# A change to a kernel

A Trainium2 kernel in Tile. Each change is traced through the code before it is run; then its result is given, and at the end why.

## The reference

~~~python
import numpy as np
from scipy.special import erf
def setup_inputs():
    batch, m, k, h, n = 16, 512, 768, 3072, 768
    return {
        "x": np.random.randn(batch, m, k).astype(np.float32),
        "w1": np.random.randn(k, h).astype(np.float32),
        "b1": np.random.randn(h).astype(np.float32),
        "w2": np.random.randn(h, n).astype(np.float32),
    }
def reference(x: np.ndarray, w1: np.ndarray, b1: np.ndarray,
              w2: np.ndarray) -> np.ndarray:
    y = np.matmul(x, w1) + b1
    y = 0.5 * y * (1.0 + erf(y / np.sqrt(2.0)))
    return np.matmul(y, w2).astype(np.float32)
import numpy as _np_drawn
_drawn = setup_inputs
def setup_inputs():
    _np_drawn.random.seed(137043012)
    return _drawn()
~~~

## The kernel

This version passes the check below.

~~~python
from contextlib import ExitStack
import concourse.bass as bass
import concourse.tile as tile
from concourse import bass_utils, mybir
from concourse._compat import with_exitstack
from concourse.masks import make_identity
FP32 = mybir.dt.float32
F16 = mybir.dt.float16
P = 128
ADD = mybir.AluOpType.add
SUB = mybir.AluOpType.subtract
GELU = mybir.ActivationFunctionType.Gelu
PSUM = bass.MemoryType.PSUM
B11, B21, T1, B22, T3, T2, T4 = range(7)
RAW = {B11: (0, 0), T1: (0, 1), B21: (1, 0), B22: (1, 1)}
@with_exitstack
def kernel_body(
    ctx: ExitStack,
    tc: tile.TileContext,
    x: bass.AP,
    w1: bass.AP,
    b1: bass.AP,
    w2: bass.AP,
    out: bass.AP,
):
    nc = tc.nc
    B, M, K = x.shape
    H = w1.shape[1]
    N = w2.shape[1]
    R = B * M
    SB = 1024
    RH = SB // 2
    nsb = R // SB
    KQ = K // P // 2
    NH = H // P // 2
    N2 = N // 2
    NU = RH // P
    xr = x.rearrange("b (s p) k -> p (b s) k", p=P)
    orr = out.rearrange("b (s p) n -> p (b s) n", p=P)
    w1r = w1.rearrange("(kc p) c -> p kc c", p=P)
    w2r = w2.rearrange("(hc s p) n -> p s hc n", s=2, p=P)
    NQ = NH // 2
    N4 = N2 // 2
    FQ = 2 * N4
    wp = ctx.enter_context(tc.tile_pool(name="wp", bufs=1))
    pp = ctx.enter_context(tc.tile_pool(name="pp", bufs=1, space=PSUM))
    dp = ctx.enter_context(tc.tile_pool(name="dp", bufs=1, space=bass.MemoryType.DRAM))
    w1s = [dp.tile([P, 7 * KQ * P], F16, name=f"w1s{n}") for n in range(NH)]
    w2s = {(p, q): dp.tile([P, NQ, N4], F16, name=f"w2s{p}{q}")
           for p in range(1, 8) for q in range(1, 8)}
    ONE = 2
    WB = NQ * N4
    SBUFS = NH * RH
    LB = NQ * 2 * P
    RING = 10
    PAR = 2 * RH * N2 // P
    GR = 4 * NH * RH
    XT_N, XS_N = 4 * KQ * RH, 3 * KQ * RH
    WT_N = 7 * KQ * P
    W2_N = 2 * NH * N4
    GS_N = NH * P
    o_pw = 2 * GR
    o_wt = o_pw + 3 * 1024
    o_tmp = o_wt + 3 * WT_N
    o_x0 = o_tmp + 8 * RH
    o_x1 = o_x0 + W2_N + 2 * GS_N + W2_N
    o_w2 = o_x1 + XT_N + XS_N
    o_ring = o_wt + 2 * WT_N
    o_sum = o_ring + RING * WB
    o_lev = o_sum + 2 * SBUFS
    o_par = o_lev + 8 * LB
    assert XT_N + XS_N <= o_x1 - o_x0 and 2 * GS_N + PAR <= XT_N and W2_N <= XS_N
    assert 2 * XT_N + XS_N + 2 * WT_N + 3 * K <= GR
    arena = wp.tile([P, max(o_w2 + 4 * W2_N, o_par + 4 * PAR)], F16, name="arena")
    def cut(off, n, pattern=None, **dims):
        ap = arena[:, off:off + n]
        return ap.rearrange(pattern, **dims) if pattern else ap
    def halves(off):
        return [cut(off + h * (GR // 2), GR // 2, "p (c a r) -> p c a r", c=NH, a=2)
                for h in range(2)]
    Gs = [halves(0), halves(GR)]
    def g_of(sb):
        return Gs[min(sb, 1)]
    def xt_at(off):
        return cut(off, XT_N, "p (a c r) -> p a c r", a=2, c=2 * KQ)
    def xs_at(off):
        return [cut(off + k * (XS_N // 3), XS_N // 3, "p (c r) -> p c r", c=KQ)
                for k in range(3)]
    XTs = {0: xt_at(o_x0), 1: xt_at(o_x1)}
    XSs = {0: xs_at(o_x0 + XT_N), 1: xs_at(o_x1 + XT_N)}
    for sb in range(2, nsb):
        XTs[sb] = xt_at(sb % 2 * XT_N)
        XSs[sb] = xs_at(2 * XT_N)
    def wt_at(off):
        return cut(off, WT_N)
    def w1_raw(wt):
        return wt[:, 0:4 * KQ * P].rearrange("p (k c) -> p k c", c=2 * P)
    def w1_op(wt, slot):
        raw = wt[:, 0:4 * KQ * P].rearrange("p (a k b c) -> p a b k c", a=2, k=KQ, b=2)
        if slot in RAW:
            return raw[:, RAW[slot][0], RAW[slot][1]]
        return wt[:, slot * KQ * P:(slot + 1) * KQ * P].rearrange("p (k c) -> p k c", c=P)
    o_wt2 = 2 * XT_N + XS_N
    wt_own = [wt_at(o_wt + k * WT_N) for k in range(3)]
    W2P = 2 * W2_N
    o_far = [o_w2 + W2P, o_w2 + W2P + WT_N, o_w2 + W2P + 2 * WT_N, o_w2 + W2P - WT_N]
    slots = dict(enumerate([wt_at(o_wt + k * WT_N) for k in range(3)] + [wt_at(o) for o in o_far]))
    slots.update({7: slots[0], 8: slots[1], 9: slots[2], 10: slots[3], 11: slots[4]})
    wt_late = [wt_at(o_wt2), wt_at(o_wt2 + WT_N)] + wt_own[:2]
    wt_far = [wt_at(o_lev + 8 * RH + k * WT_N) for k in range(3)]
    assert 8 * RH + 3 * WT_N <= 8 * LB
    xh_late = [cut(o_wt2 + 2 * WT_N + k * K, K) for k in range(3)]
    pws = [cut(o_pw + k * 1024, 1024).bitcast(FP32) for k in range(3)]
    ring = [cut(o_ring + k * WB, WB, "p (c n) -> p c n", c=NQ) for k in range(RING)]
    GA, GB = [cut(o_sum + k * SBUFS, SBUFS, "p (c r) -> p c r", c=NH) for k in range(2)]
    lev = [[cut(o_lev + (4 * b + k) * LB, LB, "p (c r) -> p c r", c=NQ) for k in range(4)]
           for b in range(2)]
    lev0 = [cut(o_par + PAR + k * LB, LB, "p (c r) -> p c r", c=NQ) for k in range(4)]
    par = [cut(o_par + k * PAR, PAR).bitcast(FP32).rearrange(
        "p (r t h n) -> p r t h n", r=2, t=2, h=2) for k in range(4)]
    def tmp_at(off):
        return cut(off, 4 * RH).bitcast(FP32).rearrange("p (a r) -> p a r", a=2)
    tmps = [tmp_at(o_par + 3 * k * PAR) for k in range(2)]
    tmps0 = [tmp_at(o_lev + 4 * k * RH) for k in range(2)]
    tmps1 = [tmp_at(o_tmp + 4 * k * RH) for k in range(2)]
    o_stage = o_wt + PAR
    stage = [cut(o_stage + k * WB, WB, "p (c n) -> p c n", c=NQ)
             for k in range((o_x0 - o_stage) // WB)]
    w2rows = [cut(o_w2 + k * W2P, W2P, "p (c n) -> p c n", c=NH) for k in range(2)]
    w2v = {}
    for k, pair in enumerate(((B11, T3), (B21, B22))):
        for m, slot in enumerate(pair):
            w2v[slot] = w2rows[k][:, :, m * N2:(m + 1) * N2].rearrange("p c (h n) -> p h c n", h=2)
    for slot, off in ((T2, o_x0), (T1, o_x0 + W2_N + 2 * GS_N), (T4, o_x1 + XT_N)):
        w2v[slot] = cut(off, W2_N, "p (h c n) -> p h c n", h=2, c=NH)
    GS = [cut(o, GS_N, "p (c r) -> p c r", c=NH)
          for o in (o_x0 + W2_N, o_x0 + W2_N + GS_N, o_x1, o_x1 + GS_N)]
    osbs = [[cut(o + a * 2 * N, 2 * N).bitcast(FP32) for a in range(2)]
            for o in (o_wt, o_x1 + 2 * GS_N)]
    par02, par04, par1, par4 = [cut(o, PAR).bitcast(FP32).rearrange(
        "p (r t h n) -> p r t h n", r=2, t=2, h=2)
        for o in (o_wt, o_x1, 2 * XT_N, o_x1 + 2 * GS_N)]
    par11 = cut(o_w2, W2P).bitcast(FP32).rearrange("p (c n) -> p c n", c=NH)[:, 0:8, 0:N4].rearrange(
        "p (r t h) n -> p r t h n", r=2, t=2)
    osbs1 = [[cut(XT_N + 6 * N + k % 2 * 2 * N2, 2 * N2).bitcast(FP32),
              cut(XT_N + k % 3 * 2 * N, 2 * N).bitcast(FP32)] for k in range(NU)]
    def strip(h, a, c, r):
        return Gs[0][h][:, c:c + NQ, a, r:r + 2 * P]
    def wb_at(off):
        return cut(off, WB, "p (c n) -> p c n", c=NQ)
    S = [strip(0, a, c, r) for r in (0, 2 * P) for c in (0, NQ) for a in range(2)]
    hyb_lev = [[S[0], S[1], Gs[0][1][:, 0:NQ, 0, 2 * P:RH], S[2]],
               [S[3], S[4], Gs[0][1][:, 0:NQ, 1, 2 * P:RH], S[6]],
               [S[5], S[7], S[0], S[1]],
               [S[2], S[3], S[4], S[6]],
               [S[5], S[0], S[7], S[2]]]
    spare = stage + [wb_at(2 * XT_N + o) for o in
                     (PAR, PAR + WB, XT_N, XT_N + WB)]
    xh_mid = [cut(2 * XT_N + XT_N + 2 * WB + k * K, K) for k in (2, 3, 4, 0, 1)]
    assert XT_N + 2 * WB + 5 * K == GR // 2
    w4 = {7: stage[6], 5: stage[4], 6: stage[5], 4: wb_at(o_x0 + W2_N)}
    hyb_w = [{7: stage[3], 5: stage[0], 6: stage[1], 4: stage[2]}, w4, w4,
             {7: stage[0], 5: stage[1], 6: stage[2], 4: stage[3]},
             {7: stage[6], 5: stage[4], 6: stage[5], 4: stage[1]}]
    b1t = wp.tile([P, 2 * NH], FP32, name="b1t")
    ident = wp.tile([P, P], F16, name="ident")
    bX = [pp.tile([P, 512], FP32, name=f"bX{k}") for k in range(2)]
    bY = [pp.tile([P, 512], FP32, name=f"bY{k}") for k in range(2)]
    bZ = pp.tile([P, 512], FP32, name="bZ")
    bW = pp.tile([P, 512], FP32, name="bW")
    bT = [pp.tile([P, 2 * KQ, P], F16, name=f"bT{k}") for k in range(2)]
    with tc.manual_schedule():
        soon, queue, late, slow = [], [], [], []
        def tt(o, a, b, op):
            nc.vector.tensor_tensor(out=o, in0=a, in1=b, op=op)
        def later(n, f, q=None):
            (queue if q is None else q).append((70 + n * 0.52, f))
        def sums(ns):
            for q in (soon, queue):
                while q and ns >= q[0][0] * 0.6:
                    ns -= q[0][0]
                    q.pop(0)[1]()
        def flush(q):
            while q:
                q.pop(0)[1]()
        wts = {}
        def hi_of(n):
            sb, k = divmod(n, NH)
            return k if sb < ONE else k // 2 + NQ * (k % 2)
        def load_wt(n):
            hi = hi_of(n)
            if n >= NH:
                sb, k = divmod(n, NH)
                wts[n] = wt_far[k - 4] if 4 <= k < 7 else wt_late[(sb + 2 + k - 7 * (k > 6)) % 4]
                nc.sync.dma_start(out=wts[n], in_=w1s[hi][:])
                return
            wts[n] = slots[n]
            nc.gpsimd.dma_start(out=w1_raw(wts[n]), in_=w1r[:, :, 2 * hi * P:2 * (hi + 1) * P])
        def keep(n):
            nc.sync.dma_start(out=w1s[hi_of(n)][:], in_=wts[n])
        def prep_wt(n, ks=()):
            o = {s: w1_op(wts[n], s) for s in range(7)}
            early = ((T3, B22, T1, SUB), (T2, T3, B11, ADD), (T4, B21, T2, SUB), (T1, T1, B11, SUB))
            usual = ((T3, B22, T1, SUB), (T1, T1, B11, SUB), (T2, B22, T1, SUB), (T4, B21, T2, SUB))
            for d, a, b, op in [early[k] for k in ks] if ks else usual:
                later(KQ * P, lambda d=d, a=a, b=b, op=op: tt(o[d], o[a], o[b], op), soon)
        def load_w2(k, c0, c1):
            nc.gpsimd.dma_start(out=w2rows[k][:, c0:c1, :], in_=w2r[:, k, c0:c1, :])
        W2C = 3
        def prep_w2(d, c, q):
            a, b = {T1: (T3, B11), T2: (B22, T1), T3: (B22, T3), T4: (B21, T2)}[d]
            o = [w2v[s][:, :, c:c + W2C, :] for s in (d, a, b)]
            later(2 * W2C * N4, lambda: tt(*o, SUB), q)
        SLOT = {1: B11, 2: B21, 3: B22, 4: T4, 5: T1, 6: T2, 7: T3}
        puts, raws, LAG = [], [], [2]
        def quarters(p):
            w = w2v[SLOT[p]]
            return w[:, 0, 0:NQ, :], w[:, 1, 0:NQ, :], w[:, 0, NQ:NH, :], w[:, 1, NQ:NH, :]
        def split_w2(p, t, q=None, ns=(7, 5, 6, 4)):
            b11, b12, b21, b22 = quarters(p)
            def put(q, src, eng=nc.sync):
                eng.dma_start(out=w2s[p, q][:], in_=src)
            t = {n: spare[k] for n, k in zip((7, 5, 6, 4), t)}
            for n, a, b in ((7, b22, b12), (5, b12, b11), (6, b22, t[5]), (4, b21, t[6])):
                def f(n=n, a=a, b=b):
                    tt(t[n], a, b, SUB)
                    puts.append([LAG[0], lambda eng: put(n, t[n], eng)])
                if n in ns:
                    later(WB, f, slow if q is None else q)
        def load_w2s(m, qs):
            for q in qs:
                nc.sync.dma_start(out=hyb_w[m][q], in_=w2s[HYBRID[m][1], q][:])
        def raw_w2(p):
            b11, _, b21, b22 = quarters(p)
            for n, b in ((1, b11), (2, b21), (3, b22)):
                raws.append(lambda p=p, n=n, b=b: nc.sync.dma_start(out=w2s[p, n][:], in_=b))
        ORDER = (1, 6, 2, 7, 5, 4, 3)
        w2_order = [(ORDER[0], q) for q in (1, 2, 5, 6)]
        for i in range(1, 8):
            for d, q in ((0, 1), (1, 7), (0, 5), (1, 3), (0, 6), (1, 4), (0, 2)):
                if 0 <= i - d < 7:
                    w2_order.append((ORDER[i - d], q))
        w2_at = {pq: n for n, pq in enumerate(w2_order)}
        def ring_of(sb, n):
            return ring[((sb - ONE) * 49 + n) % RING]
        def load_ring(sb, n):
            if n < 49 and sb < nsb:
                nc.sync.dma_start(out=ring_of(sb, n), in_=w2s[w2_order[n]][:])
        xhs = {}
        def xh_of(sb, t):
            if sb < ONE:
                return cut(sb * GR + GR // 2 + t * K, K)
            return xh_mid[t % 5 if t < 5 else t - 5] if sb == ONE else xh_late[t % 3]
        def load_x(sb, t):
            xhs[t] = xh_of(sb, t)
            nc.gpsimd.dma_start(out=xhs[t], in_=xr[:, sb * 8 + t, :])
        def xT_of(sb, t):
            return XTs[sb][:, t // NU, :, (t % NU) * P:(t % NU + 1) * P]
        def transpose_dma(sb, t):
            nc.sync.dma_start_transpose(out=xT_of(sb, t), in_=xhs[t])
        def copy_halves(out, in_):
            for c in (slice(0, KQ), slice(KQ, 2 * KQ)):
                nc.scalar.copy(out=out[:, c, :], in_=in_[:, c, :])
        def transpose_pe(sb, t, copy=nc.scalar.copy):
            for kc in range(2 * KQ):
                nc.tensor.transpose(out=bT[t % 2][:, kc, :], in_=xhs[t][:, kc * P:(kc + 1) * P],
                                    identity=ident[:])
            copy(out=xT_of(sb, t), in_=bT[t % 2][:])
        def blocks(sb):
            XT = XTs[sb]
            return [XT[:, a, c:c + KQ, :] for a in range(2) for c in (0, KQ)]
        def x_sums(sb, q, r=slice(0, RH), ks=range(4)):
            A11, A12, A21, A22 = [a[:, :, r] for a in blocks(sb)]
            S1, S2, S4 = [a[:, :, r] for a in XSs[sb]]
            n = KQ * len(range(RH)[r])
            ops = ((S1, A21, A22, ADD), (S2, S1, A11, SUB), (A21, A11, A21, SUB), (S4, A12, S2, SUB))
            for k in ks:
                later(n, lambda k=k: tt(*ops[k]), q)
        def g_sum(k, U, c0=0, c1=NH, q=None):
            G1, G2 = g_of(U // NU)
            r = slice(U % NU * P, (U % NU + 1) * P)
            g11, g21 = G1[:, c0:c1, 0, r], G1[:, c0:c1, 1, r]
            g12, g22 = G2[:, c0:c1, 0, r], G2[:, c0:c1, 1, r]
            s = [t[:, c0:c1, :] for t in GS]
            a, b, op = ((g21, g22, ADD), (s[0], g11, SUB), (g11, g21, SUB), (g12, s[1], SUB))[k]
            later((c1 - c0) * P, lambda: tt(s[k], a, b, op), q)
        G1, G2 = Gs[1]
        OPERAND = {1: G1[:, :, 0, :], 2: G2[:, :, 0, :], 3: GB, 4: G2[:, :, 1, :],
                   5: GA, 6: GB, 7: G1[:, :, 1, :]}
        HYBRID = ((0, 2), (0, 4), (1, 4), (1, 1), (1, 2))
        def operand(sb, p):
            return OPERAND[p] if sb else Gs[0][1][:, :, p // 4, :]
        def half_sums(c, ks=(0, 1, 2)):
            g11, g21, g22 = G1[:, c, 0, :], G1[:, c, 1, :], G2[:, c, 1, :]
            n = len(range(NH)[c]) * RH
            for k in ks:
                o, a, b, op = ((GA[:, c, :], g21, g22, ADD), (GB[:, c, :], GA[:, c, :], g11, SUB),
                               (g21, g11, g21, SUB))[k]
                later(n, lambda o=o, a=a, b=b, op=op: tt(o, a, b, op))
        def s4_sum(r, h):
            c, rr = slice(h * NQ, (h + 1) * NQ), slice(r * 2 * P, (r + 1) * 2 * P)
            later(NQ * 2 * P, lambda: tt(GB[:, c, rr], G2[:, c, 0, rr], GB[:, c, rr], SUB))
        def lev_of(i):
            return lev[(i - 1) % 2] if i else lev0
        def lev_sums(i, c0=0, c1=NQ, ks=(0, 1, 2, 3), q=None, m=None):
            A = OPERAND[ORDER[i]] if m is None else operand(*HYBRID[m])
            levs = None if m is None else hyb_lev[m]
            a11, a12 = A[:, c0:c1, 0:2 * P], A[:, NQ + c0:NQ + c1, 0:2 * P]
            a21, a22 = A[:, c0:c1, 2 * P:RH], A[:, NQ + c0:NQ + c1, 2 * P:RH]
            s = [t[:, c0:c1, :] for t in (lev_of(i) if levs is None else levs)]
            for k in ks:
                a, b, op = ((a21, a22, ADD), (s[0], a11, SUB), (a11, a21, SUB),
                            (a12, s[1], SUB))[k]
                later((c1 - c0) * 2 * P, lambda k=k, a=a, b=b, op=op: tt(s[k], a, b, op), q)
        class Unit1:
            F = RH
            C = KQ
            def __init__(self, g, sb, k):
                self.g, self.sb, self.k = g, sb, k
                self.hi = hi_of(sb * NH + k)
                self.wt = wts[k if sb < ONE else sb * NH + k]
                self.G = g_of(sb)
                self.XS = XSs[sb]
            def mm(self, p, dst, first, c0, c1):
                A11, A12, A21, A22 = blocks(self.sb)
                a, slot = {1: (A11, B11), 2: (A12, B21), 3: (self.XS[2], B22), 4: (A22, T4),
                           5: (self.XS[0], T1), 6: (self.XS[1], T2), 7: (A21, T3)}[p]
                for c in range(c0, c1):
                    nc.tensor.matmul(out=dst[:, 0:RH], lhsT=w1_op(self.wt, slot)[:, c, :],
                                     rhs=a[:, c, :], start=first and c == 0,
                                     stop=c == self.C - 1, skip_group_check=True)
            def alloc(self):
                self.tmp = (tmps1 if self.sb < ONE else
                            tmps0 if self.sb > ONE and self.k < 4 else tmps)[self.g % 2]
            def c12(self):
                return self.tmp[:, 0, :]
            def c22(self):
                return self.tmp[:, 1, :]
            def right_done(self):
                hi = self.hi
                nc.scalar.activation(out=self.G[1][:, hi, :, :], in_=self.tmp, func=GELU,
                                     bias=b1t[:, 2 * hi + 1:2 * hi + 2])
            def left_done(self, row, bank):
                hi = self.hi
                nc.scalar.activation(out=self.G[0][:, hi, row, :], in_=bank[:, 0:RH], func=GELU,
                                     bias=b1t[:, 2 * hi:2 * hi + 1])
        class Unit2:
            F = N2
            C = NH
            def __init__(self, g, sb, u):
                self.g, self.sb, self.u = g, sb, u
                self.lean = sb > 0
                self.o = osbs1[u - NU] if self.lean else osbs[u % 2]
            def mm(self, p, dst, first, c0, c1):
                if p in (2, 4) or self.lean and p == 1:
                    return
                r = slice(self.u * P, (self.u + 1) * P)
                G1, G2 = g_of(self.sb)
                w = w2v[SLOT[p]]
                for c in range(c0, c1):
                    a = {1: G1[:, c, 0, r], 3: GS[3][:, c, :], 5: GS[0][:, c, :], 6: GS[1][:, c, :],
                         7: GS[2][:, c, :]}[p]
                    nc.tensor.matmul(out=dst[:, 0:N2], lhsT=a, rhs=w[:, :, c, :],
                                     start=first and c == 0, stop=c == self.C - 1,
                                     skip_group_check=True)
            def alloc(self):
                pass
            def rows(self, o):
                return o[:, self.u // 2, self.u % 2].rearrange("p h n -> p (h n)")
            def c12(self):
                return self.o[0] if self.lean else self.o[0][:, N2:N]
            def c22(self):
                return self.o[1][:, N2:N]
            def right_done(self):
                nc.gpsimd.dma_start(out=orr[:, self.sb * 8 + self.u, N2:N], in_=self.o[0]) if self.lean else \
                    nc.sync.dma_start(out=orr[:, self.sb * 8 + self.u, :], in_=self.o[0])
            def left_done(self, row, bank):
                if self.lean and row == 0:
                    return
                if self.lean:
                    tt(self.o[1][:, 0:N2], bank[:, 0:N2], self.rows(par4), ADD)
                else:
                    nc.scalar.copy(out=self.o[row][:, 0:N2], in_=bank[:, 0:N2])
                if row == 1:
                    eng = nc.gpsimd if self.lean else nc.sync
                    eng.dma_start(out=orr[:, self.sb * 8 + NU + self.u, :], in_=self.o[1])
        units3 = {}
        class Unit3:
            F = FQ
            C = 2 * NQ
            def __init__(self, g, sb, i):
                self.g, self.sb, self.i = g, sb, i
                self.p = ORDER[i]
                units3[self.p] = self
                add, dst = {1: (None, 0), 6: (0, 1), 2: (0, 0), 7: (1, 2), 5: (None, 3),
                            3: (1, 1), 4: (2, 0)}[self.p]
                self.add = None if add is None else par[add]
                self.dst = par[dst]
                self.alloc = lambda: None
            def mm(self, q, dst, first, c0, c1, ts=(0, 1)):
                A = OPERAND[self.p]
                s = lev_of(self.i)
                n = w2_at[self.p, q]
                w = ring_of(self.sb, n)
                for c in range(NQ):
                    for t in ts:
                        r = slice(t * P, (t + 1) * P)
                        rr = slice((2 + t) * P, (3 + t) * P)
                        a = {1: A[:, c, r], 2: A[:, NQ + c, r], 4: A[:, NQ + c, rr],
                             3: s[3][:, c, r], 5: s[0][:, c, r], 6: s[1][:, c, r],
                             7: s[2][:, c, r]}[q]
                        nc.tensor.matmul(out=dst[:, t * N4:(t + 1) * N4], lhsT=a,
                                         rhs=w[:, c, :],
                                         start=first and c == 0 and t == ts[0],
                                         stop=c == NQ - 1, skip_group_check=True)
                load_ring(self.sb, n + RING)
            def last(self, banks):
                for t in range(2):
                    self.mm(4, banks[t], True, 0, self.C, (t,))
                    o = self.dst[:, 1, t, 0, :]
                    tt(o, banks[t][:, t * N4:(t + 1) * N4], o, ADD)
                    (nc.sync, nc.scalar)[t].dma_start(out=orr[:, self.sb * 8 + 2 + t, N2:N2 + N4], in_=o)
            def quarter(self, o, r, h):
                return o[:, r, :, h, :]
            def bank(self, b):
                return b[:, 0:FQ].rearrange("p (t n) -> p t n", t=2)
            def c12(self):
                return self.quarter(self.dst, 0, 1)
            def c22(self):
                return self.quarter(self.dst, 1, 1)
            def right_done(self):
                pass
            def store(self, r):
                bottom, right = {2: (0, 0), 3: (0, 1), 4: (1, 0), 5: (1, 1)}[self.p]
                s0 = self.sb * 8 + bottom * NU + 2 * r
                eng = nc.sync if self.sb + 1 == nsb and self.p != 2 else nc.gpsimd
                eng.dma_start(out=orr[:, s0:s0 + 2, right * N2:(right + 1) * N2],
                              in_=self.dst[:, r].rearrange("p t h n -> p t (h n)"))
            def store_quarter(self, r, h):
                s0 = self.sb * 8 + 2 * r
                c0 = N2 + h * N4
                nc.sync.dma_start(out=orr[:, s0:s0 + 2, c0:c0 + N4], in_=self.dst[:, r, :, h, :])
            @property
            def ends(self):
                return self.sb + 1 == nsb and self.p == ORDER[-1]
            def left_done(self, row, bank):
                o = self.quarter(self.dst, row, 0)
                if self.add is None:
                    nc.scalar.copy(out=o, in_=self.bank(bank))
                else:
                    nc.vector.tensor_tensor(out=o, in0=self.bank(bank),
                                            in1=self.quarter(self.add, row, 0), op=ADD)
                if row == 1:
                    self.finish()
            def finish(self):
                if not self.ends and self.p in (2, 3, 4):
                    self.store(0)
                    self.store(1)
                if self.p == 5:
                    for r in range(2):
                        later(2 * N2, lambda r=r: tt(par[1][:, r], par[1][:, r], par[3][:, r],
                                                     ADD), soon)
            def c22_sum(self, r):
                tt(par[3][:, r], par[2][:, r], par[3][:, r], ADD)
                self.store(r)
        class UnitH(Unit3):
            def __init__(self, g, sb, m):
                self.g, (self.sb, self.p) = g, HYBRID[m]
                self.lev, self.w = hyb_lev[m], dict(hyb_w[m])
                b11, _, b21, b22 = quarters(self.p)
                self.w.update({1: b11, 2: b21, 3: b22})
                self.add = par1 if self.sb and self.p == 2 else None
                self.dst = {(0, 2): par02, (0, 4): par04, (1, 1): par1, (1, 4): par4,
                            (1, 2): par11}[self.sb, self.p]
                self.alloc = lambda: None
            def mm(self, q, dst, first, c0, c1):
                A, s = operand(self.sb, self.p), self.lev
                for c in range(NQ):
                    for t in range(2):
                        r = slice(t * P, (t + 1) * P)
                        rr = slice((2 + t) * P, (3 + t) * P)
                        a = {1: A[:, c, r], 2: A[:, NQ + c, r], 4: A[:, NQ + c, rr],
                             3: s[3][:, c, r], 5: s[0][:, c, r], 6: s[1][:, c, r],
                             7: s[2][:, c, r]}[q]
                        nc.tensor.matmul(out=dst[:, t * N4:(t + 1) * N4], lhsT=a,
                                         rhs=self.w[q][:, c, :],
                                         start=first and c == 0 and t == 0,
                                         stop=c == NQ - 1, skip_group_check=True)
            def finish(self):
                if self.sb and self.p != 2:
                    return
                for n in range(NU):
                    o = orr[:, self.sb * 8 + self.p // 4 * NU + n, 0:N2].rearrange(
                        "p (h n) -> p h n", h=2)
                    d = self.dst[:, n // 2, n % 2]
                    if self.sb:
                        nc.gpsimd.dma_start(out=o, in_=d)
                    else:
                        nc.gpsimd.dma_start(out=o, in_=d, accum_op=ADD)
        def p1(u, c0, c1):
            u.mm(1, bX[u.g % 2], True, c0, c1)
        def copy_xy(u):
            if isinstance(u, Unit2) and u.lean:
                nc.scalar.copy(out=bY[u.g % 2][:, 0:u.F], in_=u.rows(par1))
                return
            nc.scalar.copy(out=bY[u.g % 2][:, 0:u.F], in_=bX[u.g % 2][:, 0:u.F])
        def add_c22(u):
            w = u.pw[0]
            if isinstance(u, Unit3):
                nc.vector.tensor_tensor(out=u.c22(), in0=u.bank(bY[u.g % 2]), in1=u.bank(w), op=ADD)
            else:
                nc.vector.tensor_tensor(out=u.c22(), in0=bY[u.g % 2][:, 0:u.F],
                                        in1=w[:, 0:u.F], op=ADD)
        def p7(u):
            u.mm(7, bY[u.g % 2], False, 0, u.C)
            add_c22(u)
            if isinstance(u, Unit3) and u.ends:
                u.store_quarter(1, 1)
                u.left_done(1, bY[u.g % 2])
        def p5(u):
            u.mm(5, bW, True, 0, u.C)
            w = pws[u.g % 2]
            nc.scalar.copy(out=w[:, 0:u.F], in_=bW[:, 0:u.F])
            u.pw = [w, w]
            if isinstance(u, Unit3) and u.add is not None:
                u.pw[0] = pws[2]
                nc.vector.tensor_tensor(out=u.bank(u.pw[0]), in0=u.bank(bW),
                                        in1=u.quarter(u.add, 1, 1), op=ADD)
        def p3(u):
            u.mm(3, bZ, False, 0, u.C)
            w = u.pw[1]
            if isinstance(u, Unit3):
                nc.vector.tensor_tensor(out=u.c12(), in0=u.bank(bZ), in1=u.bank(w), op=ADD)
                if u.ends:
                    u.store(0)
            else:
                nc.vector.tensor_tensor(out=u.c12(), in0=bZ[:, 0:u.F], in1=w[:, 0:u.F], op=ADD)
        def p4(u):
            if isinstance(u, Unit3) and u.ends:
                u.last(bX)
                return
            u.mm(4, bY[u.g % 2], False, 0, u.C)
            u.left_done(1, bY[u.g % 2])
        def p6(u):
            u.mm(6, bY[u.g % 2], False, 0, u.C)
            on_act = isinstance(u, Unit3) or isinstance(u, Unit2) or (isinstance(u, Unit1) and u.sb >= ONE and u.g % 2)
            if isinstance(u, Unit3) and u.add is not None:
                nc.vector.tensor_tensor(out=u.bank(bZ), in0=u.bank(bY[u.g % 2]),
                                        in1=u.quarter(u.add, 0, 1), op=ADD)
            elif on_act:
                nc.scalar.copy(out=bZ[:, 0:u.F], in_=bY[u.g % 2][:, 0:u.F])
            else:
                nc.vector.tensor_copy(out=bZ[:, 0:u.F], in_=bY[u.g % 2][:, 0:u.F])
        def p2(u):
            u.mm(2, bX[u.g % 2], False, 0, u.C)
            u.alloc()
            u.left_done(0, bX[u.g % 2])
        def period(i, j, fill):
            if isinstance(j, Unit1) and isinstance(i, Unit3):
                p1(i, 0, i.C)
                copy_xy(i)
                p7(j)
                fill(1)
                p3(j)
                j.right_done()
                p2(i)
                fill(2)
                p5(i)
                fill(3)
                p4(j)
                fill(4)
                p6(i)
                fill(5)
                fill(6)
                return
            if i:
                p1(i, 0, i.C)
                copy_xy(i)
            lean = isinstance(j, Unit2) and j.lean and isinstance(i, Unit2)
            if lean:
                p5(i)
            if j:
                p7(j)
            fill(1)
            if i and not lean:
                p5(i)
            fill(2)
            if j:
                p3(j)
            fill(3)
            if i:
                p6(i)
            if j:
                j.right_done()
            fill(4)
            if j:
                p4(j)
            fill(5)
            if i:
                p2(i)
            fill(6)
        xf = cut(GR, 8 * K).bitcast(FP32).rearrange("p (t k) -> p t k", t=4)
        wf = cut(GR + 8 * K, 8 * KQ * P).bitcast(FP32).rearrange("p (k c) -> p k c", c=2 * P)
        bf = cut(GR + 8 * K + 8 * KQ * P, 2 * P).bitcast(FP32)[0:2 * NH, :]
        idf = cut(GR + 8 * K + 8 * KQ * P + 2 * P, 2 * P).bitcast(FP32)
        assert 8 * K + 8 * KQ * P + 4 * P <= GR // 2
        for t in range(4):
            nc.sync.dma_start(out=xf[:, t, :], in_=xr[:, t, :])
        wts[0] = slots[0]
        for half in range(2):
            r = slice(half * KQ, (half + 1) * KQ)
            nc.sync.dma_start(out=wf[:, r, :], in_=w1r[:, r, 0:2 * P])
        nc.scalar.dma_start(out=bf, in_=b1.rearrange("(hc p) -> hc p", p=P))
        zero = XTs[1][:, 0]
        nc.vector.memset(zero[:, 0, :], 0.0)
        nc.scalar.activation(out=zero[:, 1, 0:1], in_=zero[:, 0, 0:1], func=GELU)
        make_identity(nc, ident[:])
        make_identity(nc, idf)
        nc.gpsimd.tensor_copy(out=xh_of(0, 4)[:, 0:1], in_=xf[:, 0, 0:1])
        load_wt(1)
        for t in range(4, 8):
            load_x(0, t)
        for n in range(2, 4):
            load_wt(n)
        def spin(n):
            for k in range(n):
                nc.tensor.matmul(out=(bX[1], bY[1])[k % 2][:], lhsT=zero[:, 0, 0:P], rhs=zero[:, 0, :],
                                 start=True, stop=True, skip_group_check=True)
        spin(9)
        for t in range(4):
            xhs[t] = xh_of(0, t)
            nc.vector.tensor_copy(out=xhs[t], in_=xf[:, t, :])
            transpose_pe(0, t, copy_halves if t == 3 else nc.scalar.copy)
            if t == 0:
                nc.tensor.transpose(out=bW[:, 0:2 * NH], in_=bf, identity=idf[0:2 * NH, 0:2 * NH])
                nc.scalar.copy(out=b1t[:], in_=bW[:, 0:2 * NH])
            spin(2)
        for r, c in ((slice(0, KQ), slice(0, P)), (slice(0, KQ), slice(P, 2 * P)),
                     (slice(KQ, 2 * KQ), slice(0, 2 * P))):
            nc.vector.tensor_copy(out=w1_raw(wts[0])[:, r, c], in_=wf[:, r, c])
        banks = {(0, 0): (bX[0], bY[0]), (1, 0): (bX[1], bY[1]),
                 (0, 1): (bW, bZ), (1, 1): (bX[1], bY[1])}
        def plain(n, row, side, half, r=slice(0, RH)):
            slot = ((B11, T1), (B21, B22))[half][side]
            for c in range(KQ):
                nc.tensor.matmul(out=banks[n, row][side][:, r], lhsT=w1_op(wts[n], slot)[:, c, :],
                                 rhs=blocks(0)[2 * row + half][:, c, r],
                                 start=half == 0 and c == 0 and r.start == 0,
                                 stop=half == 1 and c == KQ - 1, skip_group_check=True)
        def plain_done(n, row, side):
            nc.scalar.activation(out=Gs[0][side][:, n, row, :], in_=banks[n, row][side][:, 0:RH],
                                 func=GELU, bias=b1t[:, 2 * n + side:2 * n + side + 1])
        top, bottom = slice(0, 2 * P), slice(2 * P, RH)
        prep_wt(0, range(3))
        flush(soon)
        for half in range(2):
            for side in range(2):
                plain(0, 0, side, half)
        for side in range(2):
            plain_done(0, 0, side)
        prep_wt(1, range(3))
        flush(soon)
        plain(1, 0, 0, 0)
        transpose_pe(0, 4)
        plain(1, 0, 0, 1)
        plain_done(1, 0, 0)
        transpose_pe(0, 5, nc.vector.tensor_copy)
        plain(1, 0, 1, 0)
        transpose_pe(0, 6)
        plain(1, 0, 1, 1)
        plain_done(1, 0, 1)
        plain(0, 1, 0, 0, top)
        plain(0, 1, 1, 0, top)
        transpose_pe(0, 7, nc.vector.tensor_copy)
        plain(0, 1, 0, 1, top)
        plain(0, 1, 1, 1, top)
        for side in range(2):
            for half in range(2):
                plain(1, 1, side, half, top)
        x_sums(0, soon, top, (0, 1))
        x_sums(0, soon, bottom, (0, 1))
        flush(soon)
        for side in range(2):
            for half in range(2):
                plain(0, 1, side, half, bottom)
            plain_done(0, 1, side)
        plain(1, 1, 0, 0, bottom)
        plain(1, 1, 0, 1, bottom)
        plain_done(1, 1, 0)
        plain(1, 1, 1, 0, bottom)
        prep_wt(2)
        last = [soon.pop()]
        for k in (2, 3):
            for r in (top, bottom):
                x_sums(0, soon, r, (k,))
        flush(soon)
        soon += last
        seq = ([(0, k) for k in range(7)] +
               [(1, 0), (1, 1), (1, 2), (0, 7), (1, 3), (0, 8), (1, 4), (0, 9), (1, 6), (0, 10), (0, 11),
                (1, 5), (1, 10), (1, 11), (1, 7), (1, 8), (1, 9)])
        at = {u: n for n, u in enumerate(seq)}
        over = {7: 0, 8: 1, 9: 2, 10: 3, 11: 4}
        def load_next_x(sb, ts):
            for t in ts:
                load_x(sb, t)
        w2_at_pos = {8: (0, 0, 2), 9: (0, 2, 4), 11: (0, 4, 6), 13: (0, 6, 8),
                     at[1, 6] + 1: (0, 8, 10), at[1, 6] + 2: (0, 10, 12),
                     at[1, 5] + 1: (1, 7, 12), at[1, 10] + 1: (1, 0, 3), at[1, 11] + 1: (1, 3, 7)}
        def loads_a(pos):
            if pos == 0:
                load_wt(4)
                load_next_x(1, (0, 4, 1, 5))
                load_wt(5)
                load_next_x(1, (2, 6, 3, 7))
                load_wt(6)
            for n in range(7, NH):
                if pos == at[1, over[n]] + 1:
                    load_wt(n)
            if pos in w2_at_pos:
                load_w2(*w2_at_pos[pos])
        X1_PE = (3, 7)
        X1_AT = ((5, 2), (6, 1))
        KEEP = {at[1, 0]: range(7), at[0, 7] + 1: (7,), at[0, 8]: (8,), at[0, 9]: (9,), at[0, 10]: (10,), at[0, 11]: (11,)}
        def transposes_a(pos):
            for t in (pos - 1, pos + 3):
                if t not in X1_PE:
                    transpose_dma(1, t)
        def fill_a(pos, slot):
            if pos == 2 and slot == 1:
                plain(1, 1, 1, 1, bottom)
                plain_done(1, 1, 1)
            if (pos, slot) in X1_AT:
                transpose_pe(1, X1_PE[X1_AT.index((pos, slot))])
            if pos == at[1, 0] - 1 and slot == 2:
                x_sums(1, soon, slice(RH // 2, RH), (0, 1))
            if slot == (1 if pos < at[1, 0] else 4) and pos + 1 < len(seq) and seq[pos + 1][0] == 0:
                prep_wt(seq[pos + 1][1])
            if slot == 4:
                if pos in (3, 4):
                    prep_wt(pos - 3, (3,))
                for m, c in ((21, 9), (22, 0), (23, 3), (23, 6)):
                    if pos == m:
                        prep_w2(T2, c, queue)
                        prep_w2(T3, c, late if m == 23 else queue)
                if pos == 23:
                    for c in range(0, NH, W2C):
                        prep_w2(T4, c, late)
            if slot == 1:
                if pos == at[1, 0] - 2:
                    x_sums(1, soon, slice(0, RH // 2), (0, 1))
                if pos == at[1, 0]:
                    x_sums(1, soon, ks=(2, 3))
                if pos == at[0, NH - 1] + 2:
                    for c in range(0, NH, W2C):
                        prep_w2(T1, c, queue)
                    for k in (0, 1):
                        g_sum(k, 0)
            if pos > at[0, NH - 1]:
                if slot in (1, 4):
                    sums((0, 1100, 0, 0, 1500)[slot])
            elif slot in (1, 2, 4, 5):
                sums((0, 600, 300, 0, 600, 300)[slot])
            if slot == 5:
                loads_a(pos)
                if pos < 5:
                    transposes_a(pos)
                for n in KEEP.get(pos, ()):
                    keep(n)
            if slot == 6:
                flush(soon)
        def fill_mm1(sb, k, slot):
            n = sb * NH + k
            if sb > ONE and k in (0, 1) and slot == 2:
                units3[5].c22_sum(k)
            if slot == 1:
                if k in (6, 10):
                    lev_sums(0, *((0, 3) if k == 6 else (3, 5)), q=soon)
                elif k >= 3 and k % 2 == 1:
                    m = (k - 3) // 2
                    half_sums(slice(m, m + NQ + 1, NQ), (0, 1, 2) if m < 4 else (0, 1))
                    if k == 9:
                        lev_sums(1, 0, 3)
                        lev_sums(2, 0, 3)
                sums(500)
            if slot == 4:
                sums(1500)
            if slot == 5:
                sums(500)
            if slot == 3 and sb + 1 < nsb:
                if 1 <= k < 9:
                    load_x(sb + 1, k - 1)
                if 3 <= k < 11:
                    transpose_dma(sb + 1, k - 3)
            if slot == 5:
                for m in {0: (3, 4), 1: (5, 6, 7), 2: (8,), 3: (9,), 4: (10,), 8: (11,)}.get(k, ()):
                    if sb * NH + m not in wts:
                        load_wt(sb * NH + m)
                if k >= 3:
                    for m in range(2 * (k - 3), min(2 * (k - 2), RING)):
                        load_ring(sb, m)
            if slot == 6:
                flush(soon)
        def drain(slot, n=0, eng=nc.sync, wait=True):
            for f in puts:
                f[0] -= 1
            while puts and not (wait and puts[0][0] > 0):
                puts.pop(0)[1](eng)
            for f in raws[:n]:
                f()
            del raws[:n]
        def fill_mm2_one(sb, U, slot):
            if slot == 1:
                flush(queue)
                g_sum(2, U, q=soon)
                if U == 0:
                    g_sum(3, U, q=soon)
                flush(soon)
                if U == 0:
                    for p in (1, 2, 3, 5, 6, 7, 4):
                        raw_w2(p)
                    w4 = (6, 4, 5, 3)
                    split_w2(4, w4, ns=(5, 6, 4))
                    split_w2(1, (0, 1, 2, 6))
                    split_w2(2, (3, 0, 1, 2))
                    split_w2(4, w4, ns=(7,))
            drain(slot, 2 if U == 0 and slot > 1 else 0)
            if slot == 2:
                soon.extend(late)
                late.clear()
                if U + 1 < NU:
                    g_sum(0, U + 1, q=soon)
            if slot == 3 and U > 0:
                g_sum(3, U, q=soon)
            if slot == 4 and U + 1 < NU:
                g_sum(1, U + 1, q=soon)
            if U + 2 == NU and slot == 5:
                lev_sums(None, m=0, ks=(0, 1, 3))
            if U + 1 == NU and slot == 4:
                lev_sums(None, m=0, ks=(2,))
            if slot > 1:
                sums(1200)
            if slow and (U and slot > 1 or slot > 4):
                slow.pop(0)[1]()
                if slow and slot == 6:
                    slow.pop(0)[1]()
            if slot == 6 and U + 1 == NU:
                flush(slow)
                flush(queue)
        def fill_hyb(sb, m, slot):
            drain(slot, int(slot > 1))
            if m == 0 and slot == 1:
                load_w2s(1, (4,))
                lev_sums(None, m=1)
            if m == 0 and slot == 6:
                lev_sums(None, m=2)
            if m == 2 and slot == 1:
                load_w2s(3, (5, 6, 7, 4))
                lev_sums(None, m=3, ks=(0, 1, 2))
            if m == 2 and slot == 4:
                lev_sums(None, m=3, ks=(3,))
            if m == 3 and slot == 1:
                load_w2s(4, (5, 6, 7))
                lev_sums(None, m=4, ks=(0, 1, 2))
            if m == 3 and slot == 4:
                lev_sums(None, m=4, ks=(3,))
            if m == 4 and slot == 1:
                load_w2s(4, (4,))
            if m == 2 and slot == 5:
                for p in (6, 7):
                    split_w2(p, (7, 8, 9, 10))
            if slow and (m == 2 or slot in (1, 4, 6)):
                slow.pop(0)[1]()
            if m == 4 and slot == 2:
                for k in (0, 1):
                    g_sum(k, NU)
            if slot > 0:
                sums(1200)
            if slot == 6:
                flush(queue)
                if m == 2:
                    load_next_x(2, range(5))
                if m == 4:
                    for t in range(3):
                        transpose_dma(2, t)
                    load_next_x(2, range(5, 8))
                    for t in range(3, 5):
                        transpose_dma(2, t)
        def fill_lean(sb, k, slot):
            U = NU + k
            drain(slot)
            if slot == 1:
                flush(queue)
                g_sum(2, U, q=soon)
                flush(soon)
            if slot == 2 and k + 1 < NU:
                g_sum(0, U + 1, q=soon)
            if slot == 3:
                g_sum(3, U, q=soon)
            if slot == 4 and k + 1 < NU:
                g_sum(1, U + 1, q=soon)
            if k == 0 and slot == 4:
                LAG[0] = 3
                for p in (5, 3):
                    split_w2(p, (0, 2, 3, 5))
            if slot > 1:
                sums(1200)
            if slow and slot in (2, 5):
                slow.pop(0)[1]()
            if k == 1 and slot == 2:
                for n in range(2):
                    load_wt(2 * NH + n)
            if k == 0 and slot == 6:
                for t in range(5, 8):
                    transpose_dma(2, t)
            if k == 3 and slot == 3:
                x_sums(2, soon)
            if k == 3 and slot == 5:
                for n in (2, 3):
                    load_wt(2 * NH + n)
            if slot == 6 and k == NU - 1:
                flush(soon)
                flush(queue)
                flush(slow)
                drain(slot, wait=False)
        def fill_mm2_two(sb, k, slot):
            if k == 0:
                if slot == 1:
                    lev_sums(0, NQ - 1, NQ, (0, 1), soon)
                    flush(soon)
                    lev_sums(0, NQ - 1, NQ, (2, 3), soon)
                    half_sums(slice(NQ - 1, NQ), (0, 1))
                    lev_sums(1, 3, NQ - 1)
                if slot == 6:
                    flush(queue)
                    half_sums(slice(NH - 1, NH), (0, 1))
                    lev_sums(1, NQ - 1, NQ)
                    flush(queue)
                    lev_sums(2, 3, NQ)
                    for m in (NQ - 2, NQ - 1):
                        half_sums(slice(m, m + NQ + 1, NQ), (2,))
            elif slot == 1:
                if k in (2, 3, 4, 5):
                    lev_sums(k + 1)
                if k == 4:
                    s4_sum(1, 1)
                    s4_sum(0, 1)
            if k == 1 and slot == 4:
                s4_sum(1, 0)
                s4_sum(0, 0)
            if k == 1 and slot < 4:
                sums(300)
            elif k > 0 or slot > 1:
                sums(1200)
            if slot == 6 and k > 0:
                flush(queue)
            if k == 6:
                if slot == 1:
                    flush(soon)
                if sb + 1 == nsb and slot in (1, 2):
                    units3[5].c22_sum(slot - 1)
            if sb + 1 < nsb:
                if k in (0, 5, 6) and slot == 6:
                    load_wt((sb + 1) * NH + max(k - 4, 0))
                if k == 6 and slot == 1:
                    x_sums(sb + 1, queue)
        units = [(Unit1, sb, k) for sb, k in seq]
        units += [(Unit2, 0, k) for k in range(NU)]
        units += [(UnitH, 1, m) for m in range(len(HYBRID))]
        units += [(Unit2, 1, k) for k in range(NU)]
        for sb in range(ONE, nsb):
            units += [(Unit1, sb, k) for k in range(NH)]
            units += [(Unit3, sb, k) for k in range(7)]
        prev = None
        for g, (kind, sb, k) in enumerate(units):
            if g < 2:
                loads_a(g)
                if g:
                    transposes_a(g)
                continue
            cur = kind(g, sb, k)
            if g < len(seq):
                period(cur, prev, lambda slot: fill_a(g, slot))
            else:
                f = {Unit1: fill_mm1, Unit2: fill_lean if sb else fill_mm2_one, UnitH: fill_hyb,
                     Unit3: fill_mm2_two}[kind]
                period(cur, prev, lambda slot: f(sb, k, slot))
            prev = cur
        period(None, prev, lambda slot: None)
_INS = ['x', 'w1', 'b1', 'w2']
_OUTS = [((16, 512, 768), 'float32')]
def kernel(**inputs):
    import numpy as _np
    import concourse.bacc as _bacc
    import concourse.tile as _tile
    from concourse import mybir as _mybir
    from concourse.bass_utils import run_bass_kernel_spmd as _run
    nc = _bacc.Bacc("TRN2", target_bir_lowering=False, num_devices=1)
    arrays, args = {}, []
    for name in _INS:
        a = _np.ascontiguousarray(inputs[name])
        if a.dtype.kind in "iu":
            a = a.astype(_np.int64)
        arrays[f"in_{name}_dram"] = a
        args.append(nc.dram_tensor(f"in_{name}_dram", a.shape, _mybir.dt.from_np(a.dtype), kind="ExternalInput").ap())
    for i, (shape, dtype) in enumerate(_OUTS):
        dt = _mybir.dt.from_np(_np.dtype(dtype))
        args.append(nc.dram_tensor(f"out_{i}_dram", shape, dt, kind="ExternalOutput").ap())
    with _tile.TileContext(nc) as tc:
        kernel_body(tc, *args)
    r = _run(nc, [arrays], core_ids=[0])
    got = tuple(r.results[0][f"out_{i}_dram"] for i in range(len(_OUTS)))
    return got[0]
~~~

## The check

Each version is built for the chip and then run in the instruction-level simulator with its race detector on. The run must end, and the outputs must be finite and agree with the reference within bounds. A version can fail by a data race, a semaphore race, a deadlock, NaN or inf, wrong values, a read of memory that it has not written, or a refusal by the build. The simulator fills memory that was never written with NaN and refuses most reads of bytes that still belong to an earlier tile. Tile gives a tile its slot at its first write; tiles of one tag take their slots in the order in which the code first writes them, while other ready work may be reordered; a deadlock over slots is found when the kernel is built. The race detector takes semaphore waits and drains, with what follows from them, as order. Queue order serves between TensorE's matmuls and transposes, except in the row-tile case below; on another engine it does not order a compute instruction's write after an earlier compute instruction's read, whatever the distance. It also counts as data races, when nothing orders them, two engines on one PSUM bank and 32-partition quadrant, reads included; two matmuls from different row tiles of one tiling mode into one bank and quadrant; and two Pool instructions in which different Q7 cores both read or both write the same 16 partitions, the cores being counted from each operand's start partition. A wait on an engine's compute instruction covers its earlier compute instructions. Most reads of SBUF or PSUM bytes last written under another tensor's name are refused, padding included.

## Change 1, to the kernel above

~~~diff
--- before.py
+++ after.py
@@ -159,9 +159,9 @@
     xh_mid = [cut(2 * XT_N + XT_N + 2 * WB + k * K, K) for k in (2, 3, 4, 0, 1)]
     assert XT_N + 2 * WB + 5 * K == GR // 2
     w4 = {7: stage[6], 5: stage[4], 6: stage[5], 4: wb_at(o_x0 + W2_N)}
-    hyb_w = [{7: stage[3], 5: stage[0], 6: stage[1], 4: stage[2]}, w4, w4,
-             {7: stage[0], 5: stage[1], 6: stage[2], 4: stage[3]},
-             {7: stage[6], 5: stage[4], 6: stage[5], 4: stage[1]}]
+    wp2 = {7: stage[3], 5: stage[0], 6: stage[1], 4: stage[2]}
+    wp1 = {7: wb_at(o_wt), 5: wb_at(o_x0 + W2_N + WB), 6: stage[4], 4: wb_at(o_wt + WB)}
+    hyb_w = [wp2, w4, w4, wp1, wp2]
     b1t = wp.tile([P, 2 * NH], FP32, name="b1t")
     ident = wp.tile([P, P], F16, name="ident")
     bX = [pp.tile([P, 512], FP32, name=f"bX{k}") for k in range(2)]
@@ -823,7 +823,7 @@
                     split_w2(1, (0, 1, 2, 6))
                     split_w2(2, (3, 0, 1, 2))
                     split_w2(4, w4, ns=(7,))
-            drain(slot, 2 if U == 0 and slot > 1 else 0)
+            drain(slot, 3 if U == 0 and slot > 1 else int(U + 1 == NU))
             if slot == 2:
                 soon.extend(late)
                 late.clear()
@@ -847,27 +847,29 @@
                 flush(slow)
                 flush(queue)
         def fill_hyb(sb, m, slot):
-            drain(slot, int(slot > 1))
+            drain(slot)
             if m == 0 and slot == 1:
                 load_w2s(1, (4,))
                 lev_sums(None, m=1)
             if m == 0 and slot == 6:
                 lev_sums(None, m=2)
+            if m == 1 and slot == 1:
+                load_w2s(3, (5,))
             if m == 2 and slot == 1:
-                load_w2s(3, (5, 6, 7, 4))
                 lev_sums(None, m=3, ks=(0, 1, 2))
+            if m == 2 and slot == 3:
+                load_w2s(3, (6,))
+            if m == 2 and slot == 6:
+                load_w2s(3, (7, 4))
             if m == 2 and slot == 4:
                 lev_sums(None, m=3, ks=(3,))
             if m == 3 and slot == 1:
-                load_w2s(4, (5, 6, 7))
                 lev_sums(None, m=4, ks=(0, 1, 2))
             if m == 3 and slot == 4:
                 lev_sums(None, m=4, ks=(3,))
-            if m == 4 and slot == 1:
-                load_w2s(4, (4,))
             if m == 2 and slot == 5:
-                for p in (6, 7):
-                    split_w2(p, (7, 8, 9, 10))
+                split_w2(6, (7, 8, 9, 10))
+                split_w2(7, (5, 6, 7, 8))
             if slow and (m == 2 or slot in (1, 4, 6)):
                 slow.pop(0)[1]()
             if m == 4 and slot == 2:
@@ -900,8 +902,8 @@
                 g_sum(1, U + 1, q=soon)
             if k == 0 and slot == 4:
                 LAG[0] = 3
-                for p in (5, 3):
-                    split_w2(p, (0, 2, 3, 5))
+                split_w2(5, (4, 0, 1, 3))
+                split_w2(3, (2, 5, 6, 4))
             if slot > 1:
                 sums(1200)
             if slow and slot in (2, 5):
~~~

### Trace

1. Hunks in order.
- `hyb_w`: m0 and m4 share `wp2` (stage 3, 0, 1, 2). m3 uses `wp1`, with two blocks at `o_wt`, one at `o_x0 + W2_N + WB`, and `stage[4]`.
- `fill_mm2_one`: raws go 3 per slot at U=0, then 1 per slot at U=3.
- `fill_hyb`: no raws are drained there; the loads for m3 are spread over m1 and m2; the loads for m4 are removed; `split_w2(7)` goes to spares 5, 6, 7, 8.
- `fill_lean`: the spares of splits 5 and 3 change.

No PSUM bank, pool tag or hand-written semaphore changes. The only memories touched are `arena` slices and the DRAM tiles `w2s`.

2. Addresses, in f16 elements per partition. WB=1152, PAR=3072, `o_wt`=52224, `o_x0`=64384, `o_x1`=76672, `o_w2`=87424. `stage[k]` = 55296+1152k for k=0..6 (stage 4 = 59904, stage 6 ends at 63360). Spares 7..10 start at 15360, 16512, 18432, 19584. GS[0] = 68992..70528, GS[1] = 70528..72064, T1 weights from 72064. `wp1`: 7 = 52224..53376, 4 = 53376..54528, 5 = 70144..71296, 6 = 59904..61056. All are in range. Every operand stays an SBUF f16 slice of shape [128, 6, 192], as before, so each remains legal for matmul, tensor_tensor and DMA.

3. Are all raw blocks written, and from finished sources? There are 21 raws in p order 1, 2, 3, 5, 6, 7, 4. U=0 slots 2..6 take 15: one p per slot, for p = 1, 2, 3, 5, 6. T1 (p5) and T2 (p6) were queued with `prep_w2(..., queue)`, and U=0 slot 1 runs `flush(queue)`, so both are complete before slots 5 and 6. U=3 slots 1..6 take the remaining 6, for p7 and p4. Those need the `late` items (T3 at c=6, all of T4). They move to `soon` at U=0 slot 2, and U=1 slot 1 runs `flush(soon)` at the latest. The count is exact and nothing is left for `fill_hyb`, whose `drain(slot)` with n=0 is therefore sufficient.

4. Are stages 0..3 filled with p=2 by m0? Slow order is 4:5, 4:6, 4:4, then 1:7, 1:5, 1:6, 1:4, then 2:7, 2:5, 2:6, 2:4, then 4:7. U=0 pops one at slot 5 and two at slot 6. U=1 pops 1:7 (slot 2), 1:5, 1:6, 1:4 (slot 5), then 2:7 and 2:5 (slot 6). U=2 pops 2:6, 2:4 and 4:7 at slots 2..4. Stage 0 held 1:7, computed at U1 slot 2 and put to DRAM two drains later at slot 4, before 2:5 overwrites it at slot 6. Stage 6 held 1:4 from U1 slot 5, put at U2 slot 1, overwritten at U2 slot 4. All four p=1 blocks are in DRAM by U2 slot 1, so every `load_w2s(3, ...)` reads written bytes.

5. Do stages 0..3 survive until m4 ends, with the reload gone? `period` runs p1, p5, p6, p2 of a unit in its own period and p7, p3, p4 in the next. m4's last read of `wp2` is p4, stage 2, in lean period k=0 between `fill(4)` and `fill(5)`. Writers in m0..m4: `par02` ends at 55296, exactly where stage 0 begins; the `wp1` blocks avoid 55296..59904; splits 6 and 7 use spares 5..10. At lean k=0 slot 4 the new splits are only appended, since pops need `slot in (2, 5)`. The slot 5 pop comes after p4 and writes stage 4. This closes by order of code.

6. Is `stage[4]` loaded with 1:6 too early? m1 and m2 both read it as w4[5]. m2's p5 is issued between `fill(1)` and `fill(2)` of period 2; the load is at slot 3. m3's p6 reads it in period 3 before `fill(4)`. Nothing writes it before lean k=0 slot 5.

7. Block 5 at 70144 straddles GS[0] and GS[1]. The load is at m1 slot 1. Unit2 U=3 read GS[0] and GS[1] in its p5 and p6, inside its own period. The next writers are `g_sum(0/1, NU)` at m4 slot 2, while m3's p5 read the block in period 3. w4[4] (68992..70144) ends exactly where this block starts, so m2's late p4 in period 3 still sees its own data.

8. Blocks 7 and 4 at `o_wt` overlay `par02`. That is m0's result, whose last use is `finish` under p4(m0) in period 1, an accumulating DMA. The loads come at m2 slot 6, later in the code. Is the DMA's completion respected? The WAR edge lies on one tile, `arena`, and Tile makes it a semaphore wait. m3 reads the blocks in period 4 (p7 and p4). The next writer at `o_wt` is `load_wt(26)` at lean k=3 slot 5, so this closes.

9. Split 7 into stages 5 and 6, which are w4[6] and w4[7]. The slow list gets eight items at m2 slot 5. Pops: 6:7 at m2 s5, 6:5 at s6, 6:6 at m3 s1, 6:4 at s4, 7:7 (stage 5) at m3 s6, 7:5 (stage 6) at m4 s1, 7:6 (spare 7) at s4, 7:4 (spare 8) at s6. m2's p6 (stage 5) ran in period 2; its p7 (stage 6) at the head of period 3. Spares 7 and 8 held 6:7 and 6:5, put by m3 s1 and s2; 6:6 read spare 8 at m3 s1, before 7:4 rewrites it. The T3 sources share `w2rows[0]` with `par11`, but `0:N4` in fp32 covers only the first 384 f16 of each row, the B11 half. T3 is intact, and B11's raws left at U=0.

10. Lean splits, LAG 3. 5:7 stage 4 at k0 s5; 5:5 stage 0 at k1 s2; 5:6 stage 1 at k1 s5; 5:4 stage 3 at k2 s2; 3:7 stage 2 at k2 s5; 3:5 stage 5 at k3 s2; 3:6 stage 6 at k3 s5; 3:4 stage 4 in the final flush. `load_wt(27)` at k3 s5 covers 54912..57600, that is stages 0 and 1. Their puts fell at k1 s5 and k2 s2, and the last read of stage 1 (by 5:4) at k2 s2. Stage 4's first content is put at k1 s2. The slow list was empty on entry (eight pops by m4 s6), so the pop dates hold. `drain(slot, wait=False)` sends the rest before the ring loads.

11. DRAM coverage: splits 1..7 each supply q 4..7 and raws supply q 1..3, so all 49 tiles are written before Unit3. Waits for the moved DMAs come from Tile's tracking; the Trainium skill's DMA page says a dependent DMA must wait on the first one's completion semaphore, and no new access bypasses that tracking. No wait is hand-written, so no removed line leaves one unmet.

12. Weighing: no overwrite ahead of a read was found. The riskiest new access is the m4 reuse of stages 0..3, closed by `if slow and slot in (2, 5)` placing the first overwrite after p4(m4). Next is `load_w2s(3, (6,))` on stage 4, closed by p5(m2) preceding `fill(2)`. The forecast is a pass.

Verdict before the run: it passes the check (chance of passing: 90 in 100).

### Result

The version passed the check. It also gave the right result on a Trainium2 chip.

## Why change 1 passed

A near version gave wrong values:

~~~text
output 0 (16, 512, 768): relative error 3.538e-01 (under 2e-2 is asked for); farthest at (3, 493, 115): -8177.59716796875 for -63.05255126953125
~~~

From that version to this one:

~~~diff
--- before.py
+++ after.py
@@ -160,7 +160,7 @@
     assert XT_N + 2 * WB + 5 * K == GR // 2
     w4 = {7: stage[6], 5: stage[4], 6: stage[5], 4: wb_at(o_x0 + W2_N)}
-    w2 = {7: stage[3], 5: stage[0], 6: stage[1], 4: stage[2]}
-    w1 = {7: wb_at(o_x0 + W2_N + WB), 5: wb_at(o_wt), 6: wb_at(o_wt + WB), 4: stage[6]}
-    hyb_w = [w2, w4, w4, w1, w2]
+    wp2 = {7: stage[3], 5: stage[0], 6: stage[1], 4: stage[2]}
+    wp1 = {7: wb_at(o_wt), 5: wb_at(o_x0 + W2_N + WB), 6: stage[4], 4: wb_at(o_wt + WB)}
+    hyb_w = [wp2, w4, w4, wp1, wp2]
     b1t = wp.tile([P, 2 * NH], FP32, name="b1t")
     ident = wp.tile([P, P], F16, name="ident")
@@ -855,11 +855,11 @@
                 lev_sums(None, m=2)
             if m == 1 and slot == 1:
-                load_w2s(3, (7,))
+                load_w2s(3, (5,))
             if m == 2 and slot == 1:
                 lev_sums(None, m=3, ks=(0, 1, 2))
             if m == 2 and slot == 3:
-                load_w2s(3, (4,))
+                load_w2s(3, (6,))
             if m == 2 and slot == 6:
-                load_w2s(3, (5, 6))
+                load_w2s(3, (7, 4))
             if m == 2 and slot == 4:
                 lev_sums(None, m=3, ks=(3,))
@@ -870,5 +870,5 @@
             if m == 2 and slot == 5:
                 split_w2(6, (7, 8, 9, 10))
-                split_w2(7, (4, 5, 7, 8))
+                split_w2(7, (5, 6, 7, 8))
             if slow and (m == 2 or slot in (1, 4, 6)):
                 slow.pop(0)[1]()
@@ -903,6 +903,6 @@
             if k == 0 and slot == 4:
                 LAG[0] = 3
-                split_w2(5, (6, 3, 2, 0))
-                split_w2(3, (1, 4, 5, 9))
+                split_w2(5, (4, 0, 1, 3))
+                split_w2(3, (2, 5, 6, 4))
             if slot > 1:
                 sums(1200)
~~~

It holds because no reload touches a hybrid weight block that a unit still needs. The tight place is `w4`, whose blocks 7 and 4 are read by m=2 one period late: `period` issues p7, p3 and p4 of the previous unit after that unit's own fills have run. `stage[6]` is `w4[7]`, so it must survive m=2. In the passing version `load_w2s(3, (6,))` at slot 3 goes to `stage[4]`, which is `w4[5]`, already read by p5 between `fill(1)` and `fill(2)`.

The near version set `4: stage[6]` and ran `load_w2s(3, (4,))` at m=2 slot 3, before p7 of m=2. That p7 then multiplied by p=1, q=4. Its result feeds `par4`, added in `left_done` row 1. The message's farthest point fits: batch 3, row 493 is row 1005 of sb 1, bottom half, lower quarter; column 115 is in the left quarter.

The near version had a second fault. Its `split_w2(3, (1, 4, 5, 9))` put 3:4 in spare 9, 18432 to 19584, by the last flush. `load_wt(24)` had filled 16896 to 19584 at k=1 slot 2, so slots T3, T2 and T4 were lost for sb 2. The passing `split_w2(3, (2, 5, 6, 4))` stays in the stage blocks.

The deciding rule is Tile's: it keeps conflicting accesses in the order written, so a read gets the last load written before it.

The trace in hindsight. Step 6, with the p7 timing in step 9, decided it: a reload may land only after the last read of the old block, and `stage[4]` passes where `stage[6]` would not. Step 3 is false in "T3 at c=6": the loop has `(23, 3), (23, 6)` and `late if m == 23`, so c=3 and c=6 both go to `late`; the conclusion stands, since both flush before U=3. Step 10 never checks the lean blocks against `wt_late[0]`, though its new blocks keep clear of it. The result settles the `par02` overlay of step 8 and the reuse of `wp2` in step 5. No step rested on left-out lines.

To carry over. When a weight reload is moved into a software-pipelined period, check the target block against products of the previous unit that `period` issues in the next period, and new scratch blocks against loads already issued there.
